# A change to a kernel

A Trainium2 kernel in raw Bass. Each change is traced through the code before it is run; then its result is given, and at the end why.

## The inputs

From the reference program:

~~~python
D_MODEL = 1024
BATCH = 1
SEQ = 512
DEPTH = 1
CHUNK = 64
Q_BLOCK = 128
MEM_LEN = 256
MIX_WIDTH = D_MODEL
FOX_WIDTH = MIX_WIDTH // 2
FOX_HEAD_DIM = 64
FOX_HEADS = FOX_WIDTH // FOX_HEAD_DIM
GLA_WIDTH = MIX_WIDTH - FOX_WIDTH
GLA_HEADS = 4
GLA_VALUE_DIM = GLA_WIDTH // GLA_HEADS
GLA_KEY_DIM = GLA_VALUE_DIM // 2
GLA_KEY_WIDTH = GLA_HEADS * GLA_KEY_DIM
GLA_GATE_RANK = 16
GLA_TAU = 16.0
XATTN_HEADS = 4
XATTN_HEAD_DIM = D_MODEL // XATTN_HEADS
D_FF = 4 * D_MODEL
EPS = 1e-6
IN_SIZES = (FOX_WIDTH, FOX_WIDTH, FOX_WIDTH, FOX_HEADS,
            GLA_KEY_WIDTH, GLA_KEY_WIDTH, GLA_WIDTH, GLA_GATE_RANK, GLA_WIDTH)
IN_WIDTH = sum(IN_SIZES)
HEAD_DIM = 64
DA_HEADS = 8
DA_V_DIM = 2 * HEAD_DIM
NSA_HEADS = 16
NSA_GROUPS = 2
NSA_HPG = NSA_HEADS // NSA_GROUPS
CMP_BLOCK = 32
CMP_STRIDE = 16
CMP_HIDDEN = 256
SLC_BLOCK = 64
SLC_TOPN = 16
WIN = 512
SLC_Q_BLOCK = 64
D_FF_2 = 2816
ROPE_THETA = 10000.0
NEG_INF = -1e30
FORCE_SCORE = 1e9
NSA_GATE_W = 3 * NSA_HEADS
def setup_inputs(seed=0):
    out = dict(first_inputs(seed))
    for name, value in second_inputs(seed + 1).items():
        if name != "x":
            out[name + "_2"] = value
    return out
def setup_inputs(seed=0):
    import zlib
    import numpy as np
    out = dict(_drawn_inputs(seed))
    spreads = {}
    factors = {'norm_mix_g': 2.891,
     'fox_b_f': 3.05,
     'fox_q_norm_g': 8.0,
     'fox_k_norm_g': 8.0,
     'gla_b_gate': 8.0,
     'gla_out_norm_g': 6.88,
     'norm_xattn_g': 8.0,
     'norm_mem_g': 8.0,
     'xattn_q_norm_g': 8.0,
     'xattn_k_norm_g': 8.0,
     'norm_mlp_g': 3.374,
     'ffn1_norm_2': 4.391,
     'mix_norm_2': 3.837,
     'da_head_norm_2': 35.056,
     'cmp_pos_2': 24.956,
     'ffn2_norm_2': 13.514}
    for name, (base, spread) in spreads.items():
        noise = np.random.default_rng([zlib.crc32(name.encode()), seed]).standard_normal(out[name].shape)
        drawn = base * np.exp(spread * noise) if base else spread * noise
        out[name] = __import__('jax').numpy.asarray(drawn.astype(out[name].dtype))
    for name, factor in factors.items():
        out[name] = (out[name] * factor).astype(out[name].dtype)
    return out
~~~

## The kernel

This version passes the check below. Parts that the changes do not touch are left out, as marked.

~~~python
from contextlib import ExitStack
import numpy as np
import concourse.bass as bass
from concourse import mybir
ALU = mybir.AluOpType
ACT = mybir.ActivationFunctionType
F32 = mybir.dt.float32
F32R = mybir.dt.float32r
AX = mybir.AxisListType
PART = 128
T, M, D = 512, 256, 1024
KT = D // PART
PC = 256
QT = T // PART
HALF = 64
D_FF, D_FF2 = 4096, 2816
CMP_L, CMP_S = 32, 16
NCMP = (T - CMP_L) // CMP_S + 1
# ... lines 19 to 23 left out
W1_COL, at = {}, 0
# ... lines 25 to 27 left out
W2_COL, at = {}, 0
# ... lines 29 to 31 left out
P0, at = {}, 0
# ... lines 33 to 40 left out
P = {name_: P0["mix2"] + n_ for n_, name_ in enumerate(SEQ)}
# ... lines 42 to 50 left out
ROWS, at = {}, 0
# ... lines 52 to 86 left out
    parts, where, at = [], {}, 0
# ... lines 88 to 119 left out
CONSTS, CAT = constants()
# ... lines 121 to 136 left out
def build(nc, d, out):
    ctx = ExitStack()
    with ctx:
        def sb(name, shape, dt=F32):
            return ctx.enter_context(nc.sbuf_tensor(name, shape, dt))
        def sem(name):
            return ctx.enter_context(nc.semaphore(name))
        h = sb("h", [PART, KT, T])
        xh = sb("xh", [PART, KT, T], F32R)
        xl = sb("xl", [PART, KT, T], F32R)
        ah = sb("ah", [PART, KT, T], F32R)
        al = sb("al", [PART, KT, T], F32R)
        raw = sb("raw", [PART, 2, KT, PC])
        wh = sb("wh", [PART, 2, KT, PC], F32R)
        wl = sb("wl", [PART, 2, KT, PC], F32R)
        cst = sb("cst", [PART, CONSTS.shape[1]])
# ... lines 153 to 163 left out
        N_rs = sb("N_rs", [PART, T])
# ... lines 165 to 170 left out
        arena = sb("arena", [PART, AW])
# ... lines 172 to 190 left out
        ps = [bank("score0"), bank("score1")]
        pt = [bank("turned0"), bank("turned1")]
        po = [bank("mix0"), bank("mix1")]
        def c_(name, n, rows=PART):
            return cst[0:rows, CAT[name]:CAT[name] + n]
        ident = c_("ident", PART)
# ... lines 197 to 200 left out
        ld_const, ld_early, ld_gain, ld_mem, ld_late = sem("ld_const"), sem("ld_early"), sem("ld_gain"), sem("ld_mem"), sem("ld_late")
        ld_x = [sem("ld_x" + str(n)) for n in range(5)]
        X_LOAD = [0, 1, 2, 2, 3, 3, 4, 4]
        ld_f, f_hi, f_lo = sem("ld_f"), sem("f_hi"), sem("f_lo")
        ld_h = [sem("ld_h" + str(n)) for n in range(2)]
        raw_in = [sem("raw_in0"), sem("raw_in1")]
        hi_done, conv_done = sem("hi_done"), sem("conv_done")
        hi_half, lo_half = [sem("hi_half0"), sem("hi_half1")], sem("lo_half")
        lin_done = sem("lin_done")
        lin_freed = [sem("lin_freed0"), sem("lin_freed1")]
        nm_sq, nm_ac, nm_mm, nm_std, nm_rs, nm_dg, nm_bc, nm_rb, nm_hi, nm_lo = (
            sem("nm_" + n) for n in ("sq", "ac", "mm", "std", "rs", "dg", "bc", "rb", "hi", "lo"))
        mm_sq, mm_ac, mm_mm, mm_std, mm_rs, mm_dg, mm_bc, mm_rb, mm_hi, mm_lo, mm_x = (
            sem("mm_" + n) for n in ("sq", "ac", "mm", "std", "rs", "dg", "bc", "rb", "hi", "lo", "x"))
        sm_done, sm_z = sem("sm_done"), sem("sm_z")
        hn_sq, hn_mm, hn_v, hn_std, hn_t, hn_c, hn_b, hn_out = (sem("hn_" + n) for n in ("sq", "mm", "v", "std", "t", "c", "b", "out"))
        hn_x, hn_hi, hn_lo = sem("hn_x"), sem("hn_hi"), sem("hn_lo")
        xn_sq, xn_mm, xn_std, xn_rs, xn_out = (sem("xn_" + n) for n in ("sq", "mm", "std", "rs", "out"))
        xq_r, xq_ms, xq_std, xq_v, xa_m = sem("xq_r"), sem("xq_ms"), sem("xq_std"), sem("xq_v"), sem("xa_m")
        ls_a, ls_v = sem("ls_a"), sem("ls_v")
        at_s, at_m, at_p = ([sem(f"at_{n}{a}") for a in range(2)] for n in "smp")
        at_n, at_t, at_pt, at_o, at_r, at_cf, at_sc = (sem("at_" + n) for n in ("n", "t", "pt", "o", "r", "cf", "sc"))
        cs_a, cs_m, cs_s = sem("cs_a"), sem("cs_m"), sem("cs_s")
        fin_n, fin_ss, fin_std, fin_rs = sem("fin_n"), sem("fin_ss"), sem("fin_std"), sem("fin_rs")
        gr_in = sem("gr_in")
        fin_t, fin_g, fin_hi, fin_read = sem("fin_t"), sem("fin_g"), sem("fin_hi"), sem("fin_read")
        rp_in = [sem("rp_in0"), sem("rp_in1")]
        rp_a, rp_c, rp_d, rp_s = sem("rp_a"), sem("rp_c"), sem("rp_d"), sem("rp_s")
        gl_g, gl_z, gl_y, gl_f, gl_a, gl_at, gl_i, gl_s, gl_oi, gl_on = (
# ... lines 230 to 235 stand in the diff
        vt_t, vt_c, ht_s, cs_r, gt_t, gt_c = sem("vt_t"), sem("vt_c"), sem("ht_s"), sem("cs_r"), sem("gt_t"), sem("gt_c")
        gt_s, gt_v = sem("gt_s"), sem("gt_v")
        zero_s = sem("zero_s")
        out_t, out_d = sem("out_t"), sem("out_d")
        e_half, e_add, e_sq, e_ac = sem("e_half"), sem("e_add"), sem("e_sq"), sem("e_ac")
        out_c = [sem("out_c" + str(t)) for t in range(QT)]
        lp_in = arena[:, 16000:16000 + 4 * HALF].rearrange("p (a n) -> p a n", a=4)
        A = Arena()
# ... lines 244 to 247 left out
        A = Arena()
        SM, PB, PTs = A(2, T), A(2, 2, T), A(2, T)
        att_end = A.at
        A = Arena(1024)
        A(T)
        X_h1, X_h2, X_std, X_inv, X_rs = (A(QT, 16) for _ in range(5))
        A = Arena(3072)
        H_sq = A(2, T)
        X_l = SM[0:16, 0, :]
        A = Arena(att_end)
# ... lines 258 to 267 left out
        A = Arena(16300)
        G_dec = A(2, T // HALF)
        A = Arena()
        G_kn, G_at, G_S, G_sq = A(2, 2 * PART), A(2, 2, 2 * HALF), A(2, PART), A(4, PART)
        A = Arena(2048)
# ... lines 273 to 277 left out
        A = Arena(att_end)
        A = Arena(att_end + 2 * T)
        M_sq, M_acc, M_dg = A(2, M), A(M), A(2, PART)
        N_rsm = M_sq[:, 0, :]
        A = Arena(att_end)
# ... lines 283 to 286 left out
        A = Arena(16316)
        C_r2, C_ms, C_inv, C_rq, C_nrq = A(QT), A(QT), A(QT), A(4 * QT), A(4 * QT)
        A = Arena(N_end)
        E_t, E_u = A(2, T), A(2, T)
        A = Arena(att_end)
        S_kd, S_v = A(2, 2, T), A(2, QT, PART)
        S_kc, S_vc = A(2, 2 * CKEY), A(2, 2, 2 * HALF)
        S_gate = A(QT, 48)
        mix2_at = A.at
        D_q, D_k, D_V = [], [], []
        for slot in range(2):
            if slot:
                D_on = A(2, QT, PART)
            D_q.append(A(2, T))
            D_k.append(A(2, T))
            D_V.append(A(QT, PC))
        D_t = A(2, T)
        assert A.at <= AW, A.at
        S_x2 = arena[:, D_q[1].offset % AW:D_q[1].offset % AW + 4 * T].rearrange("p (a n) -> p a n", a=4)
        S_bf, S_kr, S_kraw, S_vT = SM, PTs, PB[:, 0], PB[:, 1]
        S_gT = D_on[:, 0].rearrange("p a n -> p (a n)")
        S_hT = S_gT.rearrange("p (a n) -> p a n", a=2)
        w2_at = D_V[1].offset % AW
        A = Arena(w2_at)
        S_w2k, S_w2v, S_h1 = A(2, PART), A(2, HALF), A(2, 2, 2 * NCMP)
        A = Arena(mix2_at)
        S_qr, S_q0, S_sg = A(2, T), A(2, T), A(2, T)
# ... lines 314 to 321 stand in the diff
        w_out, w_out2 = tiles(d["w_out"]), tiles(d["w_out_2"][0])
        xwq, xwkv, xwo = tiles(d["xattn_wq"]), tiles(d["xattn_wkv"]), tiles(d["xattn_wo"])
        mw1, mw2 = tiles(d["mlp_w1"]), tiles(d["mlp_w2"])
        ffw = {n: tuple(tiles(d[f"{n}_{w}_2"][0]) for w in ("w1", "w3", "w2")) for n in ("ffn1", "ffn2")}
# ... lines 326 to 331 left out
        def _(sp):
            sp.dma_start(gT[:], d["gains"]).then_inc(ld_gain, 16)
            sp.dma_start(raw[:, 0, :, 0:SMALL], d["small"]).then_inc(raw_in[0], 16)
# ... lines 335 to 338 left out
            def first_panel(half, signal):
                ks = slice(half * KT // 2, (half + 1) * KT // 2)
                sp.dma_start(raw[:, P0["fqk"] % 2, ks, :], w_in[:, ks, W1_COL["fq"]:W1_COL["fq"] + PC]).then_inc(signal, 16)
# ... lines 342 to 345 left out
            def load(p, s, src):
                if not (isinstance(p, int) and p < 2):
                    sp.wait_ge(conv_done, p - 1)
                sp.dma_start(raw[:, s, 0:src.shape[1], 0:src.shape[2]], src).then_inc(raw_in[s], 16)
            def run(p0, n, w, col, rows=KT):
                if n <= 2:
                    for j in range(n):
                        load(p0 + j, (p0 + j) % 2, w[:, 0:rows, col + j * PC:col + (j + 1) * PC])
                    return
                for i in range(0, n // 2):
                    for j in range(2):
                        load(i * 2 + (p0 + j), (p0 + j) % 2, w[:, 0:rows, bass.ds(i * (2 * PC) + (col + j * PC), PC)])
            sp.dma_start(cst[:, 0:EARLY], d["consts"][:, 0:EARLY]).then_inc(ld_early, 16)
# ... lines 359 to 362 left out
            sp.dma_start(cst[:, EARLY:], d["consts"][:, EARLY:]).then_inc(ld_const, 16)
# ... lines 364 to 411 left out
            def swap(n, dst, raw):
                if n >= 2:
                    sp.wait_ge(rp_d, n - 1)
                for b in range(4):
                    sp.dma_start(dst[32 * b:32 * b + 32, :], raw[32 * (b ^ 1):32 * (b ^ 1) + 32, :]).then_inc(rp_in[n % 2], 16)
# ... lines 417 to 452 left out
        def _(pe):
            pe.sem_inc(fin_t, FINIT)
            def product(o, w, x, first, last):
                nc.tensor.matmul(o, w[0], x[0], start=first, stop=False)
                nc.tensor.matmul(o, w[0], x[1], start=False, stop=False)
                return nc.tensor.matmul(o, w[1], x[0], start=False, stop=last)
            def begin(p, c):
                pe.wait_ge(lin_freed[c], freed(p))
            def panel_t(p, s, act, n=T, kt=KT, each=None, at={}):
                pe.wait_ge(conv_done, p + 1)
                for c in range(2):
# ... lines 464 to 472 left out
                    mm.then_inc(lin_done, 1)
            def panel_n(p, s, act, tiles_=((0, 1), (2, 3)), at={}):
                pe.wait_ge(conv_done, p + 1)
                for c in range(2):
# ... lines 477 to 484 left out
                    mm.then_inc(lin_done, 1)
# ... lines 486 to 506 left out
            def spread_mem():
                pe.wait_ge(mm_dg, 1)
                nc.tensor.matmul(po[1][:, M:2 * M], ones, M_dg.rearrange("p a b -> p (a b)"), start=True, stop=True).then_inc(mm_bc, 1)
# ... lines 510 to 535 left out
            def run(steps):
                for _ in steps:
                    pass
# ... lines 539 to 806 left out
            def chunks_paired(p, act, pairs, each):
                pe.wait_ge(conv_done, p + 1)
                for c in range(2):
                    begin(p, c)
                for ks in pairs:
                    yield
                    for k in ks:
                        each(k)
                        for c in range(2):
                            cols = slice(c * PART, (c + 1) * PART)
                            mm = product(pl[c][:, :], (wh[:, p % 2, k, cols], wl[:, p % 2, k, cols]), (act[0][:, k, :], act[1][:, k, :]), k == 0, k == KT - 1)
                            if k == KT - 1:
                                mm.then_inc(lin_done, 1)
# ... lines 820 to 879 left out
            for u in range(2):
                tok = slice(u * 2 * PART, (u + 1) * 2 * PART)
                pe.wait_ge(fin_read, F0["xa"] + 6 + u + 1)
                for k in (6, 7):
                    for c in range(2):
                        p, cols = P0["xo"], slice(c * PART, (c + 1) * PART)
                        mm = product(pl[c][:, tok], (wh[:, p % 2, k, cols], wl[:, p % 2, k, cols]), (ah[:, k, tok], al[:, k, tok]), False, u == 1 and k == KT - 1)
                        if u and k == KT - 1:
                            mm.then_inc(lin_done, 1)
# ... lines 889 to 912 left out
            panel_t(p, p % 2, X, each=normed("mix2"), at={(1, 0): lambda: sums("mix2"), (1, 3): lambda: spread("mix2")})
            panel_t(P["kv1"], P["kv1"] % 2, X)
# ... lines 915 to 926 stand in the diff
                for br in range(2):
                    pe.wait_ge(lin_freed[1], freed(P[f"kv{br + 1}"]) + 1)
                    for t in range(QT):
                        mm = nc.tensor.transpose(pt[br][:, t * PART:(t + 1) * PART], S_vT[:, br, t * PART:(t + 1) * PART], ident)
                    mm.then_inc(vt_t, 1)
            def compress(a, part):
                q = P[f"cmp{2 * a + part}"]
# ... lines 934 to 945 stand in the diff
                pe.wait_ge(ht_s, 2)
                for a in range(2):
                    for c in range(2):
                        mm = nc.tensor.transpose(pt[1][:, (2 * a + c) * 2 * NCMP:(2 * a + c + 1) * 2 * NCMP], S_hT[0:2 * NCMP, a, c * PART:(c + 1) * PART],
                                                 cst[0:2 * NCMP, CAT["ident"]:CAT["ident"] + 2 * NCMP])
                mm.then_inc(vt_t, 1)
                yield
# ... lines 953 to 958 stand in the diff
                for g in range(2):
                    for c in range(2):
                        mm = nc.tensor.matmul(po[1][0:NCMP, g * HALF:(g + 1) * HALF], S_h1[:, 1, c, g * NCMP:(g + 1) * NCMP], S_w2v[:, c, :],
# ... lines 962 to 966 left out
            def da_panels(it, at={}, after_q=None, after_k=None):
                yield from chunks(P[f"q{it}"], X, at)
                if after_q:
                    after_q()
                yield from chunks(P[f"k{it}"], X)
                if after_k:
                    after_k()
                yield from chunks_n(P[f"v{it}"], X)
            def da(it):
                sl = it % 2
                def pair(pieces, first):
# ... lines 978 to 982 left out
                    def mix():
# ... lines 984 to 986 left out
                        for pr, t, col in pieces:
                            for b in range(t + 1):
                                mm = nc.tensor.matmul(po[pr][:, t * PART:(t + 1) * PART], PTs[:, 0, col + b * PART:col + (b + 1) * PART],
# ... lines 990 to 996 left out
                for pr in range(2):
                    for t in range(QT):
                        mm = nc.tensor.transpose(po[pr][:, t * PART:(t + 1) * PART], D_on[:, pr, t, :], ident)
                    mm.then_inc(fin_t, 1)
# ... lines 1001 to 1007 stand in the diff
                yield "da0"
                for it in range(1, 4):
                    yield from da_panels(it)
# ... lines 1011 to 1060 left out
            pe.wait_ge(conv_done, p + 1)
            for ks in (range(6), range(6, KT)):
                for c in range(2):
# ... lines 1064 to 1069 left out
                    if k == KT - 1:
                        mm.then_inc(lin_done, 1)
# ... lines 1072 to 1075 left out
            pe.wait_ge(conv_done, p + 1)
# ... lines 1077 to 1079 left out
            mm.then_inc(lin_done, 1)
            begin(p, 1)
            for u in range(2):
# ... lines 1083 to 1087 left out
                mm.then_inc(lin_done if u else e_half, 1)
# ... lines 1089 to 1112 left out
        def _(act):
            act.sem_inc(fin_hi, FINIT)
            act.sem_inc(ml_hi, 2)
            def conv(p):
# ... lines 1117 to 1119 left out
                if p >= 3:
                    act.wait_ge(lin_done, p * 2 - 2)
                nc.scalar.activation(wh[:, p % 2], raw[:, p % 2], ACT.Copy).then_inc(hi_done, 1)
            def hi(p, c):
                cols = slice(c * PART, (c + 1) * PART)
                act.wait_ge(raw_in[p % 2], landed(p))
                act.wait_ge(lin_done, 2 * (p - 2) + (2 if c or p - 2 in TOKEN else 1))
                nc.scalar.activation(wh[:, p % 2, :, cols], raw[:, p % 2, :, cols], ACT.Copy).then_inc(hi_half[c], 1)
            def tile(p, c):
                act.wait_ge(lin_done, p * 2 + (c + 1))
# ... lines 1130 to 1134 left out
            def conv_small():
                act.wait_ge(raw_in[0], landed(0))
                nc.scalar.activation(sm_h, raw[:, 0, :, 0:SMALL], ACT.Copy).then_inc(hi_done, 1)
# ... lines 1138 to 1150 left out
            def spread(name):
                act.wait_ge(nm_bc, SPREADS[name] + 1)
                nc.scalar.activation(N_rs[:], pt[0][:, :], ACT.Copy).then_inc(nm_rb, 1)
# ... lines 1154 to 1168 left out
            def attend(U, pgs, steps, scale=None, done={}):
                n = len(pgs)
                for s in range(steps):
                    for last, *outs in done.get(s, []):
                        act.wait_ge(at_o, U + last + 1)
                        for F, dst, pr in outs:
                            nc.scalar.activation(dst, po[pr][:, :], ACT.Copy).then_inc(fin_hi, 1)
# ... lines 1176 to 1197 left out
            def run(steps):
                for _ in steps:
                    pass
# ... lines 1201 to 1319 left out
            def panels():
# ... lines 1321 to 1350 left out
                nc.scalar.activation(std4[:, 0:2], po[0][:, M:M + 2], ACT.Sqrt, bias=eps, scale=1.0 / D).then_inc(mm_std, 1)
# ... lines 1352 to 1354 left out
                nc.scalar.activation(N_rsm, po[1][:, M:2 * M], ACT.Copy).then_inc(mm_rb, 1)
# ... lines 1356 to 1391 left out
            def gla():
# ... lines 1393 to 1398 left out
                for n in range(2 * QT):
# ... lines 1400 to 1402 left out
                    nc.scalar.activation(G_O[tk, n // 2, :], pt[c][tk, :], ACT.Copy).then_inc(gl_on, 1)
# ... lines 1404 to 1411 left out
                for hd in range(4):
# ... lines 1413 to 1415 left out
                    nc.scalar.activation(ah[:, 4 + hd, :], G_r[:, hd, :], ACT.Copy).then_inc(fin_hi, 1)
# ... lines 1417 to 1428 left out
            def root(j, n):
# ... lines 1430 to 1432 left out
                nc.scalar.activation(C_std[:, j % 2, 0:n], po[j % 2][:, 0:n], ACT.Sqrt, bias=eps, scale=1.0 / M).then_inc(xn_std, 1)
# ... lines 1434 to 1461 left out
            def xa():
                U = U0["xa"]
                group = {s: g for g, s in enumerate(XA_STEP)}
                for s in range(XA_STEP[-1] + 4):
                    if s - 3 in group:
# ... lines 1467 to 1469 left out
                        nc.scalar.activation(ah[:, 2 * hd:2 * hd + 2, u * M:(u + 1) * M], po[g % 2].rearrange("p (a n) -> p a n", a=2), ACT.Copy).then_inc(fin_hi, 1)
# ... lines 1471 to 1492 left out
            for r in range(0, D_FF // D):
                for j in range(4):
                    for c in range(2):
# ... lines 1496 to 1501 left out
                        nc.scalar.activation(ah[:, k, :], E_u[:, c, :], ACT.Copy).then_inc(ml_hi, 1)
# ... lines 1503 to 1506 left out
            def gated(p, dst, j):
# ... lines 1508 to 1511 left out
                for c in range(2):
                    act.wait_ge(lin_freed[c], p + 2)
                    nc.scalar.activation(dst[:, 2 * j + c, :], E_u[:, c, :], ACT.Copy).then_inc(ml_hi, 1)
# ... lines 1515 to 1528 left out
            def gates(p0):
                for i in range(0, 4):
# ... lines 1531 to 1534 left out
                    if i == 3:
                        act.wait_ge(lin_done, 2 * (p0 + 7))
                        for k in range(KT):
                            act.wait_ge(mg_t, 2 + k + 1)
                            nc.scalar.activation(xh[:, k, :], S_mg[:, k, :], ACT.Copy).then_inc(mg_hi, 1)
# ... lines 1540 to 1542 left out
            act.wait_ge(lin_done, 2 * p - 2)
            nc.scalar.activation(wh[:, p % 2, :, 0:48], raw[:, p % 2, :, 0:48], ACT.Copy).then_inc(hi_done, 1)
            def high_blocks(a):
                for j in (2 * a, 2 * a + 1):
                    act.wait_ge(cb_f, j + 1)
                    nc.scalar.activation(B_h[a][:, :, j % 2, :], S_bf[:, j % 2, 0:16 * NCMP].rearrange("p (j n) -> p j n", j=16), ACT.Copy).then_inc(cb_hi, 1)
            high_blocks(0)
            evac(P["kv1"], 0, S_kraw[:, 0, :])
# ... lines 1551 to 1556 stand in the diff
                hi(P["cmp0"], c)
            evac(P["kv2"], 0, S_kraw[:, 1, :])
            for c in range(2):
                hi(P["q0"], c)
            def copy_values():
                for br in range(2):
                    act.wait_ge(vt_t, br + 1)
# ... lines 1564 to 1573 stand in the diff
                yield
                act.wait_ge(cb_o, 1)
                act.wait_ge(zero_s, 2)
                for a in range(2):
                    half = slice(a * HALF, (a + 1) * HALF)
                    op = nc.scalar.activation(S_kc[half, :, a * CKEY:a * CKEY + NCMP], po[0][half, 0:2 * NCMP].rearrange("p (g n) -> p g n", g=2), ACT.Copy)
                op.then_inc(cb_k, 1)
                act.wait_ge(cb_o, 2)
                for n in range(4):
                    op = nc.scalar.activation(S_vc[n * CKEY:n * CKEY + NCMP, :, n // 2, n % 2 * HALF:(n % 2 + 1) * HALF],
                                              po[1][0:NCMP, 0:2 * HALF].rearrange("p (g n) -> p g n", g=2), ACT.Copy)
# ... lines 1585 to 1615 stand in the diff
                hi(k + 2, 1)
# ... lines 1617 to 1622 stand in the diff
                yield
                yield
                token_rows(v, 1, lambda t: D_V[s][:, t, :], rsc, (2, 3))
                hi(v + 2, 0)
            def da(it):
                def squares(pr):
                    for t in range(QT):
                        op = nc.scalar.activation(D_on[:, pr, t, :], po[pr][:, t * PART:(t + 1) * PART], ACT.Square,
# ... lines 1631 to 1642 left out
                yield
                for pr in range(2):
                    act.wait_ge(fin_t, FT0["da"] + it * 2 + pr + 1)
# ... lines 1646 to 1656 stand in the diff
                    yield
                    if it == 0 and n == 0:
                        hi(p + 1, 1)
# ... lines 1660 to 1731 left out
            for t in range(QT):
# ... lines 1733 to 1736 left out
                nc.scalar.activation(O_nat[:, t, 0:512], (ps[0], po[0], pt[1], pl[0])[t][:, :], ACT.Copy, scale=rsc[:, t:t + 1]).then_inc(out_c[t], 1)
        @block.vector
        def _(dve):
# ... lines 1740 to 1748 left out
            def tile(p, c):
                dve.wait_ge(lin_done, p * 2 + (c + 1))
            def conv(p):
# ... lines 1752 to 1754 left out
                nc.vector.tensor_tensor(wl[:, p % 2], raw[:, p % 2], wh[:, p % 2].bitcast(F32), ALU.subtract).then_inc(conv_done, 1)
            def lo(p, c):
                cols = slice(c * PART, (c + 1) * PART)
                dve.wait_ge(hi_half[c], HALVED[p] + 1)
                nc.vector.tensor_tensor(wl[:, p % 2, :, cols], raw[:, p % 2, :, cols], wh[:, p % 2, :, cols].bitcast(F32),
                                        ALU.subtract).then_inc(conv_done if c else lo_half, 1)
            def low(dst, full, hi, done):
                nc.vector.tensor_tensor(dst, full, hi.bitcast(F32), ALU.subtract).then_inc(done, 1)
            def accumulate(name, k):
# ... lines 1764 to 1767 left out
                nc.vector.tensor_tensor(N_acc, N_sq[:, 0, :] if k == 1 else N_acc, N_sq[:, k % 2, :], ALU.add).then_inc(nm_ac, 1)
            def norm_low(name, gain, k):
                dve.wait_ge(nm_hi, 8 * NORM[name] + k + 1)
                hi, lo = (ah, al) if name == "ffn2" else (xh, xl)
                nc.vector.scalar_tensor_tensor(lo[:, k, :], h[:, k, :], gcol(gain, k), hi[:, k, :].bitcast(F32), ALU.mult, ALU.subtract).then_inc(nm_lo, 1)
# ... lines 1773 to 1796 left out
            def add(p, c, hk, scale):
                tile(p, c)
                if scale == 1.0:
                    nc.vector.tensor_tensor(hk, pl[c][:, :], hk, ALU.add).then_inc(lin_freed[c], 1)
                else:
                    nc.vector.scalar_tensor_tensor(hk, pl[c][:, :], scale, hk, ALU.mult, ALU.add).then_inc(lin_freed[c], 1)
# ... lines 1803 to 1820 left out
            def run(steps):
                for _ in steps:
                    pass
# ... lines 1824 to 1863 left out
            nc.vector.tensor_tensor(sm_l, raw[:, 0, :, 0:SMALL], sm_h.bitcast(F32), ALU.subtract).then_inc(conv_done, 1)
# ... lines 1865 to 2141 left out
            def xa():
                U = U0["xa"]
                group = {s: g for g, s in enumerate(XA_STEP)}
                def most(g):
                    hd, u = g // 2, g % 2
                    dve.wait_ge(at_s[0], U + g + 1)
                    if u == 0:
# ... lines 2149 to 2151 left out
                        nc.vector.tensor_tensor(C_ms, ps[0][:, M:M + QT], C_r2, ALU.mult).then_inc(xq_ms, 1)
                    for a in range(2):
# ... lines 2154 to 2156 left out
                        nc.vector.tensor_tensor_reduce(out=SM[:, a, 0:M], in0=ps[a][:, 0:M], in1=causal[:, 0:M], scale=-float(M) ** -0.5, scalar=BIG,
                                                       op0=ALU.add, op1=ALU.min, accum_out=negm[:, at:at + 1]).then_inc(xa_m, 1)
# ... lines 2159 to 2195 left out
            def mlp(r):
                for j in range(4):
                    for c in range(2):
# ... lines 2199 to 2201 left out
                        nc.vector.scalar_tensor_tensor(E_t[:, c, :], pl[c][:, :], 0.0, N_rs[:], ALU.max, ALU.mult).then_inc(lin_freed[c], 1)
# ... lines 2203 to 2210 left out
            def gated(p, m, j, dst):
                for c in range(2):
                    scaled(p, c, E_t[:, c, :])
                for c in range(2):
                    dve.wait_ge(ml_s, m - ML_S0 + c + 1)
                    nc.vector.tensor_tensor(E_t[:, c, :], E_t[:, c, :], N_rs[:], ALU.mult).then_inc(ml_e, 1)
# ... lines 2217 to 2239 left out
            nc.vector.tensor_tensor(N_dg, ident.unsqueeze(1).to_broadcast([PART, QT, PART]), rsc[:].unsqueeze(2).to_broadcast([PART, QT, PART]),
# ... lines 2241 to 2243 left out
            cos, sin = c_("cos", T), c_("sin", T)
            def rope(n, out, raw, swapped):
                dve.wait_ge(rp_in[n % 2], 64 * (n // 2 + 1))
                nc.vector.tensor_tensor(swapped, swapped, sin, ALU.mult).then_inc(rp_a, 1)
                nc.vector.tensor_tensor(out, raw, cos, ALU.mult).then_inc(rp_c, 1)
                dve.wait_ge(rp_a, n + 1)
                dve.wait_ge(rp_c, n + 1)
                nc.vector.tensor_tensor(out, out, swapped, ALU.add).then_inc(rp_d, 1)
            p = P["kv0"]
            for a in range(2):
                tile(p, a)
                for g in range(2):
                    r = slice(g * HALF, (g + 1) * HALF)
                    nc.vector.tensor_tensor(S_x2[0:HALF, 2 * a + g, :], pl[a][r, :], N_rs[r, :], ALU.mult)
                    op = nc.vector.tensor_tensor(S_x2[HALF:PART, 2 * a + g, 0:T - 1], pl[a][r, 1:T], N_rs[r, 1:T], ALU.mult)
# ... lines 2259 to 2265 stand in the diff
                    j = 2 * a + g
                    if j >= 2:
                        dve.wait_ge(cb_lo, j - 1)
                    src = bass.AP(S_x2.tensor, S_x2.offset + j * T, [list(S_x2.ap[0]), [2, 16], [CMP_S, NCMP]])
                    pos = gT[:, ROWS["cmp_pos_2"] + a * 16:ROWS["cmp_pos_2"] + (a + 1) * 16].unsqueeze(2).to_broadcast([PART, 16, NCMP])
                    bf = S_bf[:, g, 0:16 * NCMP].rearrange("p (j n) -> p j n", j=16)
                    nc.vector.tensor_tensor(bf, src, pos, ALU.add).then_inc(cb_f, 1)
                    dve.wait_ge(cb_hi, j + 1)
                    low(B_l[a][:, :, g, :], bf, B_h[a][:, :, g, :], cb_lo)
            blocks(0)
            lo(P["kv2"], 0)
            scaled(P["kv1"], 1, S_vT[:, 0, :])
            lo(P["kv2"], 1)
            blocks(1)
# ... lines 2280 to 2287 stand in the diff
            scaled(P["kv2"], 1, S_vT[:, 1, :])
            lo(P["q0"], 1)
            dve.wait_ge(rp_s, 1)
            def rope_branches():
                nc.vector.memset(S_kc, 0.0)
                nc.vector.memset(S_vc, 0.0).then_inc(zero_s, 2)
# ... lines 2294 to 2308 stand in the diff
                lo(q + 1, 0)
                yield
                lo(q + 1, 1)
                if half_q:
                    half_q()
                yield
                lo(q + 2, 0)
                yield
                if it == 0:
                    lo(k, 1)
                    lo(k + 1, 0)
# ... lines 2320 to 2325 stand in the diff
                lo(k + 2, 0)
                yield
                if it == 0:
                    lo(v, 1)
                    lo(v + 1, 0)
                if after_q:
                    after_q()
                rope(n + 2, D_k[s][:, 0, :], D_k[s][:, 0, :], D_t[:, 0, :])
                yield
                lo(v + 1, 1)
                yield
                rope(n + 3, D_k[s][:, 1, :], D_k[s][:, 1, :], D_t[:, 1, :])
                yield
                yield
            def minus(pieces):
                parts = causal_parts(pieces)
                def share(j, u):
# ... lines 2343 to 2352 left out
                    for m, (col, nk, _) in enumerate(parts):
                        p = PB[:, j % 2, 0, col:col + nk]
                        op = nc.vector.scalar_tensor_tensor(p, PB[:, j % 2, 1, col:col + nk], coef[:, lo + 2 * m + 1:lo + 2 * m + 2], p, ALU.mult, ALU.add)
                    return op
                return share
            def da(it):
# ... lines 2359 to 2366 left out
                for pr in range(2):
                    op = nc.vector.tensor_tensor(D_on[:, pr], po[pr][:, :].rearrange("p (t n) -> p t n", t=QT),
                                                 hinv[:, QT * pr:QT * (pr + 1)].unsqueeze(2).to_broadcast([PART, QT, PART]), ALU.mult)
                op.then_inc(fin_rs, 1)
                yield
                for pr in range(2):
                    k = it * 2 + pr
# ... lines 2374 to 2382 stand in the diff
            def rope_ns(it, c):
                if it == 0:
                    dve.wait_ge(at_o, U0["da"] + 3 * NC)
# ... lines 2386 to 2455 left out
            def cmp_pair(it):
                g, e = it // 2, it % 2
                def top(s, a):
# ... lines 2459 to 2469 left out
                    nc.vector.tensor_tensor(sm, sm, cmpm, ALU.add).then_inc(cs_a, 1)
# ... lines 2471 to 2474 left out
                def share(j, u):
                    w = QT * 2 * CKEY
                    for a in range(2):
                        nc.vector.tensor_reduce(rsum[:, 32 + 8 * a:40 + 8 * a], PB[:, j % 2, a, 0:w].rearrange("p (u k) -> p u k", k=CKEY),
                                                AX.X, ALU.add).then_inc(cs_s, 1)
# ... lines 2480 to 2526 left out
            def merge(p0, adds):
                for i in range(0, 4):
# ... lines 2529 to 2533 left out
                    for c in range(2):
# ... lines 2535 to 2541 left out
                        if adds:
                            dve.wait_ge(lin_freed[c], p + 1)
                            nc.vector.tensor_tensor(mg, mg, SM[:, c, :], ALU.add).then_inc(mg_t, 1)
# ... lines 2545 to 2550 left out
            def end_add(u):
# ... lines 2552 to 2556 left out
                nc.vector.scalar_tensor_tensor(h[:, KT - 1, tok], pl[1 - u][:, 0:2 * PART], 0.5, h[:, KT - 1, tok], ALU.mult, ALU.add).then_inc(e_add, 1)
            def end_sum(u):
# ... lines 2559 to 2562 left out
                nc.vector.tensor_tensor(N_acc[:, tok], N_acc[:, tok], N_sq[:, 1, tok], ALU.add).then_inc(e_ac, 1)
# ... lines 2564 to 2571 left out
            for t in range(QT):
# ... lines 2573 to 2576 left out
                nc.vector.tensor_scalar(O_nat[:, t, 512:D], (ps[1], po[1], pl[1], pt[0])[t][:, :], rsc[:, t:t + 1], None, ALU.mult).then_inc(out_c[t], 1)
# ... lines 2578 to 2597 left out
~~~

## The check

Each version is built for the chip and then run in the instruction-level simulator with its race detector on. The run must end, and the outputs must be finite and agree with the reference within bounds. A version can fail by a data race, a semaphore race, a deadlock, NaN or inf, wrong values, a read of memory that it has not written, or a refusal by the build. The simulator fills memory that was never written with NaN and refuses most reads of bytes that still belong to an earlier tile.

## Change 1, to the kernel above

~~~diff
--- before.py
+++ after.py
@@ -230,6 +230,7 @@
             sem("gl_" + n) for n in ("g", "z", "y", "f", "a", "at", "i", "s", "oi", "on"))
         ml_u, ml_hi, ml_lo, ml_s, ml_e = sem("ml_u"), sem("ml_hi"), sem("ml_lo"), sem("ml_s"), sem("ml_e")
         lam_s, lam_p, lam_d = sem("lam_s"), sem("lam_p"), sem("lam_d")
+        hd_l, hd_s = sem("hd_l"), sem("hd_s")
         mg_sg, mg_e, mg_t, mg_hi, mg_lo = sem("mg_sg"), sem("mg_e"), sem("mg_t"), sem("mg_hi"), sem("mg_lo")
         cb_f, cb_hi, cb_lo, cb_o, cb_k = (sem("cb_" + n) for n in ("f", "hi", "lo", "o", "k"))
         kd = sem("kd")
@@ -314,8 +315,8 @@
         S_q = [S_q0, A(2, T)]
         S_mg = A(KT, T)
         assert A.at <= AW, A.at
-        B_h, B_l = ([x[:, 2 * a:2 * a + 2, :].rearrange("p a b -> p (a b)")[:, 0:16 * 2 * NCMP].rearrange("p (j g n) -> p j g n", j=16, g=2)
-                     for a in range(2)] for x in (ah, al))
+        B_x = [x[:, 4:8, :].rearrange("p a b -> p (a b)").rearrange("p (j n) -> p j n", j=16) for x in (ah, al)]
+        B_h, B_l = ([b[:, :, at:at + 2 * NCMP].rearrange("p j (g n) -> p j g n", g=2) for b in B_x] for at in (0, HALF))
         def tiles(w):
             return w.rearrange("(q p) n -> p q n", p=PART)
         w_in, w_in2 = tiles(d["w_in"]), tiles(d["w_in_2"][0])
@@ -915,12 +916,16 @@
             q = P["gate"]
             pe.wait_ge(conv_done, q + 1)
             for k in range(KT):
-                mm = product(po[0][0:48, :], (wh[:, q % 2, k, 0:48], wl[:, q % 2, k, 0:48]), (xh[:, k, :], xl[:, k, :]), k == 0, k == KT - 1)
+                if k:
+                    nc.tensor.matmul(po[0][0:48, :], wh[:, q % 2, k, 0:48], xl[:, k, :], start=False, stop=False)
+                mm = nc.tensor.matmul(po[0][0:HALF + 48, :], wh[:, q % 2, k, 0:HALF + 48], xh[:, k, :], start=k == 0, stop=k == KT - 1)
+                if k == 0:
+                    nc.tensor.matmul(po[0][0:48, :], wh[:, q % 2, k, 0:48], xl[:, k, :], start=False, stop=False)
             mm.then_inc(lin_done, 2)
             def turn_gates():
                 pe.wait_ge(gt_s, 1)
                 for t in range(QT):
-                    mm = nc.tensor.transpose(ps[1][:, t * 48:(t + 1) * 48], S_gT[0:48, t * PART:(t + 1) * PART], cst[0:48, CAT["ident"]:CAT["ident"] + 48])
+                    mm = nc.tensor.transpose(po[0][:, t * 48:(t + 1) * 48], S_gT[0:48, t * PART:(t + 1) * PART], cst[0:48, CAT["ident"]:CAT["ident"] + 48])
                 mm.then_inc(gt_t, 1)
             panel_t(P["kv2"], P["kv2"] % 2, X)
             def turn_values():
@@ -934,12 +939,14 @@
                 pe.wait_ge(conv_done, q + 1)
                 if part == 0:
                     pe.wait_ge(cb_lo, 2 * a + 2)
-                    if a:
-                        pe.wait_ge(gt_c, 1)
+                both = HALF + 2 * NCMP
                 for k in range(KT):
                     j = part * KT + k
-                    mm = product(ps[a][0:2 * NCMP, 0:PC], tuple(x[a][:, j].rearrange("p g n -> p (g n)") for x in (B_h, B_l)),
-                                 (wh[:, q % 2, k, :], wl[:, q % 2, k, :]), j == 0, j == 15)
+                    if j:
+                        nc.tensor.matmul(ps[a][0:2 * NCMP, 0:PC], B_x[a][:, j, 0:2 * NCMP], wl[:, q % 2, k, :], start=False, stop=False)
+                    mm = nc.tensor.matmul(ps[a][0:both, 0:PC], B_x[a][:, j, 0:both], wh[:, q % 2, k, :], start=j == 0, stop=j == 15)
+                    if j == 0:
+                        nc.tensor.matmul(ps[a][0:2 * NCMP, 0:PC], B_x[a][:, j, 0:2 * NCMP], wl[:, q % 2, k, :], start=False, stop=False)
                 mm.then_inc(lin_done, 2)
             def compress_end():
                 yield
@@ -953,6 +960,7 @@
                 yield
                 pe.wait_ge(vt_c, 3)
                 pe.wait_ge(ld_late, 16 * 6)
+                pe.wait_ge(gt_c, 1)
                 for c in range(2):
                     mm = nc.tensor.matmul(po[0][:, 0:2 * NCMP], S_w2k[:, c, :], S_h1[:, 0, c, :], start=(c == 0), stop=(c == 1))
                 mm.then_inc(cb_o, 1)
@@ -1001,7 +1009,11 @@
                 yield
                 yield
             compress(0, 0)
-            run(da_panels(0, {(0, 1): turn_values, (1, 1): turn_gates}, lambda: compress(0, 1), lambda: compress(1, 0)))
+            def between_k_and_v():
+                compress(1, 0)
+                turn_values()
+                turn_gates()
+            run(da_panels(0, {}, lambda: compress(0, 1), between_k_and_v))
             compress(1, 1)
             def panels():
                 yield "cmp"
@@ -1551,6 +1563,8 @@
             hi(P["kv2"], 0)
             hi(P["kv2"], 1)
             high_blocks(1)
+            tile(p, 0)
+            nc.scalar.activation(S_gT[0:48, :], po[0][HALF:HALF + 48, :], ACT.Copy).then_inc(hd_l, 1)
             act.wait_ge(gt_v, 1)
             nc.scalar.activation(S_gT[0:48, :], S_gT[0:48, :], ACT.Sigmoid).then_inc(gt_s, 1)
             for c in range(2):
@@ -1564,10 +1578,13 @@
                     nc.scalar.activation(S_v[:, br].rearrange("p a n -> p (a n)"), pt[br][:, :], ACT.Copy).then_inc(vt_c, 1)
             def copy_gates():
                 act.wait_ge(gt_t, 1)
-                nc.scalar.activation(S_gate.rearrange("p a n -> p (a n)"), ps[1][:, 0:QT * 48], ACT.Copy).then_inc(gt_c, 1)
+                nc.scalar.activation(S_gate.rearrange("p a n -> p (a n)"), po[0][:, 0:QT * 48], ACT.Copy).then_inc(gt_c, 1)
+            def hidden_low(a):
+                act.wait_ge(lin_done, 2 * P[f"cmp{2 * a + 1}"] + 2)
+                nc.scalar.activation(S_hT[0:2 * NCMP, a, :], ps[a][HALF:HALF + 2 * NCMP, 0:PC], ACT.Copy).then_inc(hd_l, 1)
             def hidden(a):
-                act.wait_ge(lin_done, 2 * P[f"cmp{2 * a + 1}"] + 2)
-                nc.scalar.activation(S_hT[0:2 * NCMP, a, :], ps[a][0:2 * NCMP, 0:PC], ACT.Gelu_apprx_tanh).then_inc(ht_s, 1)
+                act.wait_ge(hd_s, a + 2)
+                nc.scalar.activation(S_hT[0:2 * NCMP, a, :], S_hT[0:2 * NCMP, a, :], ACT.Gelu_apprx_tanh).then_inc(ht_s, 1)
             def compress_end():
                 act.wait_ge(vt_t, 3)
                 nc.scalar.activation(S_h1.rearrange("p a c n -> p (a c n)"), pt[1][:, 0:8 * NCMP], ACT.Copy).then_inc(vt_c, 1)
@@ -1585,31 +1602,30 @@
                 op.then_inc(cb_k, 1)
                 yield
                 yield
-            def da_panels(it, half_q=None, end_q=None, after_q=None):
+            def da_panels(it):
                 q, k, v, s = P[f"q{it}"], P[f"k{it}"], P[f"v{it}"], it % 2
                 yield
                 hi(q + 1, 1)
                 yield
-                if half_q:
-                    half_q()
                 if it:
                     act.wait_ge(at_o, it * NC + U0["da"] - NC)
                 evac(q, 0, D_q[s][:, 0, :])
                 hi(q + 2, 0)
                 yield
                 yield
-                if end_q:
-                    end_q()
                 evac(q, 1, D_q[s][:, 1, :])
                 hi(q + 2, 1)
-                if after_q:
-                    after_q()
+                if it == 0:
+                    hi(k + 1, 0)
                 yield
                 if it == 0:
                     hi(k + 1, 1)
+                    hidden_low(0)
                 yield
                 evac(k, 0, D_k[s][:, 0, :])
                 hi(k + 2, 0)
+                if it == 0:
+                    hidden(0)
                 yield
                 yield
                 evac(k, 1, D_k[s][:, 1, :])
@@ -1617,6 +1633,8 @@
                 if it == 0:
                     hi(v + 1, 0)
                     hi(v + 1, 1)
+                    copy_values()
+                    copy_gates()
                 yield
                 yield
                 token_rows(v, 0, lambda t: D_V[s][:, t, :], rsc, (0, 1))
@@ -1646,11 +1664,11 @@
                     nc.scalar.activation(ah[:, it * 2 + pr, :], po[pr][:, :], ACT.Identity, scale=gcol("da_head_norm_2", it * 2 + pr)).then_inc(fin_hi, 1)
                 yield
             hi(P["cmp1"], 0)
-            run(da_panels(0, copy_values, copy_gates, lambda: hi(P["cmp2"], 0)))
-            hidden(0)
+            run(da_panels(0))
             hi(P["q1"], 1)
+            hidden_low(1)
+            hidden(1)
             hi(P["k1"], 0)
-            hidden(1)
             def nq_panel(it, parts=2):
                 p = P[f"nq{it}"]
                 for n in range(parts):
@@ -2259,7 +2277,7 @@
                 op.then_inc(lin_freed[a], 1)
             g = P["gate"]
             dve.wait_ge(hi_done, whole(g) + 1)
-            nc.vector.tensor_tensor(wl[:, g % 2, :, 0:48], raw[:, g % 2, :, 0:48], wh[:, g % 2, :, 0:48].bitcast(F32), ALU.subtract).then_inc(conv_done, 1)
+            nc.vector.tensor_tensor(wh[:, g % 2, :, HALF:HALF + 48], raw[:, g % 2, :, 0:48], wh[:, g % 2, :, 0:48].bitcast(F32), ALU.subtract).then_inc(conv_done, 1)
             def blocks(a):
                 dve.wait_ge(lin_freed[a], freed(P["kv0"]) + 1)
                 for g in range(2):
@@ -2280,8 +2298,10 @@
             for table in (cos, sin):
                 op = nc.vector.tensor_tensor(table, table, N_rs[:], ALU.mult)
             op.then_inc(rp_s, 1)
-            tile(g, 0)
-            nc.vector.tensor_tensor(S_gT[0:48, :], po[0][0:48, :], N_rs[0:48, :], ALU.mult).then_inc(gt_v, 1)
+            dve.wait_ge(hd_l, 1)
+            nc.vector.tensor_tensor(S_gT[0:48, :], po[0][0:48, :], S_gT[0:48, :], ALU.add).then_inc(hd_s, 1)
+            dve.wait_ge(hd_s, 1)
+            nc.vector.tensor_tensor(S_gT[0:48, :], S_gT[0:48, :], N_rs[0:48, :], ALU.mult).then_inc(gt_v, 1)
             for c in range(2):
                 lo(P["cmp0"], c)
             lo(P["q0"], 0)
@@ -2294,15 +2314,13 @@
                 for br in range(2):
                     rope(R0["kv"] + br, S_kr[:, br, :], S_kraw[:, br, :], D_t[:, br, :])
             def spread_keys():
-                dve.wait_ge(gt_c, 1)
-                nc.vector.tensor_scalar(S_gate[:, 0, 0:48:3], S_gate[:, 0, 0:48:3], c_("cmpany", 1), None, ALU.mult)
                 dve.wait_ge(rp_d, R0["da"])
                 for br in range(2):
                     for g in range(2):
                         for a in range(2):
                             op = nc.vector.tensor_copy(S_kd[a * HALF:(a + 1) * HALF, br, g, :], S_kr[g * HALF:(g + 1) * HALF, br, :])
                 op.then_inc(kd, 1)
-            def da_panels(it, half_q=None, after_q=None):
+            def da_panels(it, half_q=None, after_q=None, half_k=None):
                 q, k, v, s = P[f"q{it}"], P[f"k{it}"], P[f"v{it}"], it % 2
                 n = R0["da"] + 4 * it
                 yield
@@ -2320,6 +2338,8 @@
                 rope(n, D_q[s][:, 0, :], D_q[s][:, 0, :], D_t[:, 0, :])
                 yield
                 lo(k + 1, 1)
+                if half_k:
+                    half_k()
                 yield
                 rope(n + 1, D_q[s][:, 1, :], D_q[s][:, 1, :], D_t[:, 1, :])
                 yield
@@ -2374,9 +2394,15 @@
                     dve.wait_ge(fin_hi, F0["da"] + k + 1)
                     nc.vector.scalar_tensor_tensor(al[:, k, :], po[pr][:, :], gcol("da_head_norm_2", k), ah[:, k, :].bitcast(F32), ALU.mult, ALU.subtract).then_inc(fin_read, 1)
                 yield
-            run(da_panels(0, rope_branches, spread_keys))
+            def hidden_sum(a):
+                dve.wait_ge(hd_l, a + 2)
+                nc.vector.tensor_tensor(S_hT[0:2 * NCMP, a, :], ps[a][0:2 * NCMP, 0:PC], S_hT[0:2 * NCMP, a, :], ALU.add).then_inc(hd_s, 1)
+            run(da_panels(0, rope_branches, spread_keys, lambda: hidden_sum(0)))
             lo(P["q1"], 0)
+            hidden_sum(1)
             lo(P["q1"], 1)
+            dve.wait_ge(gt_c, 1)
+            nc.vector.tensor_scalar(S_gate[:, 0, 0:48:3], S_gate[:, 0, 0:48:3], c_("cmpany", 1), None, ALU.mult)
             def compress_end():
                 for _ in range(3):
                     yield
~~~

### Trace

1. Hunks in order.
   - Two new semaphores, `hd_l` and `hd_s`.
   - `B_x` is `ah[:, 4:8]` and `al[:, 4:8]` viewed as 16 x 128. `B_h` sits at columns 0:62 and `B_l` at 64:126.
   - The PE gate product writes `po[0][0:112]`. Gate transposes move from `ps[1]` to `po[0]`.
   - `compress` writes `ps[a][0:126]` and drops its `gt_c` wait. PE `compress_end` gains `gt_c >= 1`.
   - `turn_values` and `turn_gates` move from inside the q0 panel to after k0 and `compress(1, 0)`.
   - ACT copies the upper gate half into `S_gT` (`hd_l`). `copy_gates` reads `po[0]`. `hidden_low` is new and `hidden` becomes in place.
   - ACT `da_panels` loses its callbacks and gets inline calls for `it == 0`.
   - DVE writes the gate's low weights to `wh[..., 64:112]`. It sums the halves (`hd_s`), adds `hidden_sum`, and moves the `cmpany` multiply to the end.

2. B layout. 4 x 512 = 2048 = 16 x 128 elements. 2*NCMP = 62, so B_h is 0:62 and B_l is 64:126, which are disjoint. Columns 62 and 63 hold earlier contents of `ah`/`al`. As lhsT columns they reach only output rows 62 and 63. `hidden_low` reads rows 64:126 and `hidden_sum` reads rows 0:62, so those two rows are never consumed. `pe.wait_ge(cb_lo, 2 * a + 2)` covers both halves, since each `low` follows `cb_hi`.

3. Gate algebra. For k = 0, the 112-row matmul has `start=True`, then the 48-row one adds `xl`. For k = 1..7, the 48-row one goes first and then the wide one, and `stop` is on the wide one at k = 7. The Trainium skill's PSUM page says a first_mm matmul clears the bank over the quadrants written. Rows 0:112 touch all four, so later adds land on set bits. Rows 0:48 hold hi·hi + hi·lo and rows 64:112 hold lo·hi. Their sum equals the old product. `compress` has the same form with j = 0..15 over two parts.

4. Could the DVE write of `wh[:, g % 2, :, 64:112]` hit a panel still being read? It waits `hi_done` for the gate, and ACT had waited `lin_done >= 2 * p - 2` before that, so panel g-2 is finished. Columns 48:64 are older weights that feed only rows 48:64, which nothing reads. The next writer of that slot, `hi(P["cmp0"], c)`, waits for the gate's `lin_done`. This closes.

5. Gate sum. In ACT, `tile(p, 0)` waits `lin_done >= 2*gate + 1`, and the last matmul adds 2. ACT copies rows 64:112 (start 64, 48 rows) to `S_gT[0:48]`, giving hd_l = 1. DVE waits for 1, adds `po[0][0:48]` (hd_s = 1), waits for 1, multiplies, and gives gt_v = 1. ACT then applies the sigmoid, giving gt_s = 1. The two engines' reads of `po[0]` are serial. Each DVE operation has at most one PSUM tensor input. No cycle appears.

6. Semaphore counts. hd_l goes 1 (gate), 2 (`hidden_low(0)`), 3 (`hidden_low(1)`), and `hidden_sum(a)` waits a + 2. hd_s goes 1, 2, 3, and `hidden(a)` waits a + 2. These agree.

7. Bank `po[0]`. `turn_gates` waits `gt_s >= 1`, after both reads. ACT's copy gives gt_c = 1, and the next write in `compress_end` waits `gt_c >= 1`. This closes. With `ps[1]` no longer used for gates, dropping the wait in `compress` is consistent.

8. The moved reads of `S_gT`. `S_gT = D_on[:, 0]` flattened is 512 columns. `S_hT = S_gT.rearrange("p (a n) -> p a n", a=2)`, so `S_hT[:, 0]` is `S_gT[:, 0:256]` and `S_hT[:, 1]` is `S_gT[:, 256:512]`. `turn_gates` reads `S_gT[0:48, t * PART:(t + 1) * PART]` for t = 0..3, which is all 512 columns. `hidden_low(0)` writes `S_hT[0:62, 0, :]`, so partitions 0:48 of columns 0:256 overlap the t = 0 and t = 1 reads. Is the write held until the transposes are done?

9. Removed order. Before, `copy_gates` ran as `end_q` with `act.wait_ge(gt_t, 1)`, and `hidden(0)` came after all of `da_panels(0)` on ACT. Every write to `S_hT` therefore followed the transposes.
   New ACT order for it = 0: evac(q,0), hi(k0,0), evac(q,1), hi(k0,1), hi(cmp2,0), hi(cmp2,1), `hidden_low(0)`, evac(k,0), hi(v0,0), `hidden(0)`, evac(k,1), ..., `copy_values`, `copy_gates`.
   The only wait in `hidden_low(0)` is `lin_done >= 2 * P["cmp1"] + 2`, and no earlier ACT wait names gt_t. `copy_gates` comes later in the stream.

10. New PE order: cmp0, q0, cmp1, k0, cmp2, `turn_values`, `turn_gates`, v0, cmp3. `lin_done` reaches 2*cmp1 + 2 before k0 starts. ACT may then overwrite the gates while PE still has k0 (two halves of 8 k-steps), cmp2 and 8 value transposes ahead of `turn_gates`.

11. Is the reverse order enforced, making this a certain but ordered overwrite? PE's waits up to `turn_gates` include the following.
    - k0 waits for q0's evacuations, which ACT issues before `hidden_low(0)`.
    - cmp2 waits `conv_done`, which needs `hi(k+1, 1)` on ACT (before `hidden_low(0)`) and `lo(k + 1, 1)` on DVE (before `half_k`).
    - `turn_values` waits for kv2 to be freed, which is earlier.
    - `gt_s >= 1` comes from the sigmoid, also earlier.
    None follows `hidden_low(0)`. The ACT write and the PE read are unordered in both directions.

12. The same bytes meet two more writers. DVE's `hidden_sum(0)` waits only `hd_l >= 2`, and ACT's `hidden(0)` waits only `hd_s >= 2`. Both are also unordered with `turn_gates`. `hidden_low(1)` comes after `copy_gates`, so columns 256:512 are safe. On likely timing the gates of tokens 0..255 are replaced by compression hidden values, so the values would also be wrong.

13. Remaining liveness. `copy_values` needs vt_t = 2, which PE reaches before v0. v0's halves were converted by hi(k+2, ·), issued earlier. DVE's `gt_c >= 1` wait comes after `lo(P["q1"], 1)`, fed by `hi(P["q1"], 1)` on ACT, and `copy_gates` precedes that. `hidden_low(1)` needs cmp3, whose conversion `hi(v + 1, ·)` is issued before `copy_values`. No deadlock is found.

14. Weighing. The certain fault is the missing order between ACT's `hidden_low(0)` write to `S_hT[0:62, 0]` and PE's transposes of `S_gT[0:48, 0:256]`. It holds on every schedule, and a race detector should meet it before any output comparison. Wrong gate values would be the second symptom. The forecast is a data race.

Verdict before the run: it fails with a data race (chance of passing: 3 in 100).

### Result

The version failed with a data race.

~~~text
RaceCondition: Single-core race (core 0)
READ(arena) without proper synchronization with prior op WRITE(arena) which is Activation instruction #586, but this READ is only synchronized with Activation instructions through #582.
Prior Instruction I-13706 : ACT Activation wait:S[hd_s]>=2 out=[dt.float32@arena_set+11072:[[16360, 62], [1, 256]]] in=[dt.float32@arena_set+11072:[[16360, 62], [1, 256]], 0, 1, 0] func=ActivationFunctionType.Gelu_apprx_tanh  update:S[ht_s]++1
Current Instruction I-7113 :  PE Matmult wait:S[gt_s]>=1 out=[dt.float32@mix0_set:[[512, 128], [1, 48]]] in=[dt.float32@cst_set:[[2762, 48], [1, 48]], dt.float32@arena_set+11072:[[16360, 48], [1, 128]]] start_tensor_calc=True stop_tensor_calc=True is_transpose=True tile_size=(64, 128) tile_position=(0, 0) 
~~~

## Trying a fix

Steps 8 to 12 found it: `turn_gates` is the Matmult I-7113 waiting `gt_s`>=1, and the unordered writer is `hidden(0)`, the Gelu I-13706 (#586) waiting `hd_s`>=2. A wait on `gt_t` in `hidden_low` orders all three overlapping writes.

~~~diff
--- before.py
+++ after.py
@@ -1581,4 +1581,5 @@
                 nc.scalar.activation(S_gate.rearrange("p a n -> p (a n)"), po[0][:, 0:QT * 48], ACT.Copy).then_inc(gt_c, 1)
             def hidden_low(a):
+                act.wait_ge(gt_t, 1)
                 act.wait_ge(lin_done, 2 * P[f"cmp{2 * a + 1}"] + 2)
                 nc.scalar.activation(S_hT[0:2 * NCMP, a, :], ps[a][HALF:HALF + 2 * NCMP, 0:PC], ACT.Copy).then_inc(hd_l, 1)
~~~

`hidden_low(0)` now starts after the last gate transpose; `hidden_sum(0)` and `hidden(0)` follow through `hd_l` and `hd_s`. The risk is a deadlock. By the printed lines, PE needs only q0's evacuations, both converted halves of cmp2 and the sigmoid to reach `gt_t`, all issued before the new wait or ahead of `half_k`. No count changes. The left-out SP order and a fault hidden behind this race remain open. Chance of passing: 85 in 100.

The patched version passed the check.

The run confirms that the wait closes the race, without deadlock in the simulator; no chip ran it. It cures the fault but gives up overlap: ACT holds `hidden_low(0)` and `evac(k, 0)` behind `turn_gates`. For `a` = 1 the wait is redundant. "PE needs only" is false: k0's conversion, `cb_lo` >= 4 and kv2's `lin_freed[1]` count too. Calling `turn_gates` before `compress(0, 1)` is another place, untested.

## Why change 1 failed

The deciding rule is from the Trainium skill's architecture page: engines run in parallel and are ordered only by semaphores. Before the change, `copy_gates` ran as `end_q`, ahead of `hidden(0)` on ACT, so its `gt_t` wait covered the transposes.

On a chip too, nothing orders the pair; in the order that the simulator reports, with the Gelu before the read, the transposes take compression values for gates (chip not run).

The trace in hindsight. Steps 8 to 11 decided it. Step 14 put `hidden_low(0)` first, while the message names a later writer of the same bytes, which step 12 had listed. The patched version's pass agrees with the 126-row and 112-row products, the unused rows 62 and 63 and, with the new wait added, the liveness of step 13, in the simulator. "Likely timing" in step 12 was a guess, which the message's order of operations fits. Steps 4 and 11 rest partly on the left-out panel order.

To carry over. When a change moves a write or a read of a buffer that is a view of another, list the waits that ordered the two names before, and check that a wait still orders them in the new issue order of each engine.
